# A change to a kernel

A Trainium2 kernel in raw Bass. Each change is traced through the code before it is run; then its result is given, and at the end why.

## The inputs

From the reference program:

~~~python
D_MODEL = 2048
BATCH = 1
SEQ = 1024
DEPTH = 1
DEC_BATCH = 8
DEC_SEQ = 16
PAST_LEN = 2048
CHUNK = 64
D_MIX = D_MODEL
D_GROUP = D_MIX // 4
ATT_HEADS = 8
ATT_DH = D_GROUP // ATT_HEADS
BAND = 8
REL_CLIP = 128
ML_HEADS = 4
ML_DH = D_GROUP // ML_HEADS
CONV_W = 3
S5_GROUP_CH = 16
S5_GROUPS = D_GROUP // S5_GROUP_CH
S5_STATE = 64
NORM_EPS = 1e-6
SPLITS = (D_GROUP,) * 4 + (D_GROUP,) * 5 + (2 * ML_HEADS,) + (D_GROUP,) * 4 + (D_GROUP,) * 2
D_IN = 15 * D_GROUP + 2 * ML_HEADS
kernel_name = "hybrid_streaming_encoder_step"
~~~

The reference program's inputs, by name, type and shape:

~~~text
x_prompt: float32 [1, 1024, 2048]
x_sample: float32 [8, 16, 2048]
cache_attn_k: float32 [1, 8, 512, 8, 64]
cache_attn_v: float32 [1, 8, 512, 8, 64]
state_mlstm_C: float32 [1, 8, 4, 128, 128]
state_mlstm_n: float32 [1, 8, 4, 128]
state_mlstm_m: float32 [1, 8, 4]
state_conv: float32 [1, 8, 2, 512]
state_s5_re: float32 [1, 8, 32, 64]
state_s5_im: float32 [1, 8, 32, 64]
norm_g: float32 [1, 2048]
w_in: float32 [1, 2048, 7688]
w_out: float32 [1, 2048, 2048]
attn_rel_bias: float32 [1, 8, 257]
mlstm_b_if: float32 [1, 8]
conv_w: float32 [1, 3, 512]
s5_A_re: float32 [1, 32, 64]
s5_A_im: float32 [1, 32, 64]
s5_log_dt: float32 [1, 32]
s5_B_re: float32 [1, 32, 64, 16]
s5_B_im: float32 [1, 32, 64, 16]
s5_C_re: float32 [1, 32, 16, 64]
s5_C_im: float32 [1, 32, 16, 64]
s5_D: float32 [1, 512]
s5_w_glu: float32 [1, 512, 512]
s5_b_glu: float32 [1, 512]
final_norm_g: float32 [2048]
~~~

## The kernel

This version passes the check below. Parts that the changes do not touch are left out, as marked.

~~~python
import concourse.bass as bass
from concourse import mybir
from contextlib import ExitStack
D = 2048
NP, NSTR, DT = 1024, 8, 16
NS = NSTR * DT
NT = NP + NS
TT = NT // 128
KT = D // 128
GC = NT // 3
BAND_KEYS = 640
SK = 512 + DT
LC = 8
NCP = NP // LC
NCS = NS // LC
NC = NCP + NCS
# ... lines 17 to 27 left out
NTILES = 60
def encoder_program(nc, x_all, x_t, w_in_t, w_gate, w_out_t, g_in, g_out, bias_p, bias_s, b_if, m_init,
# ... lines 30 to 38 left out
    AX = mybir.AxisListType.X
    ds = bass.ds
    def dram(name, shape):
        return nc.dram_tensor(name, shape, F, kind="Internal").ap()
    uT = dram("u_scratch", [NTILES, 128, NT])
# ... lines 44 to 49 stand in the diff
            return top.enter_context(nc.semaphore(name))
        def sb(stack, name, shape, dt=F):
            return stack.enter_context(nc.sbuf_tensor(name, shape, dt))
# ... lines 53 to 73 left out
        ident = sb(top, "ident", [128, 128])
# ... lines 75 to 81 left out
        PW = sb(top, "PW", [128, 2, LC + 1, 16])
        E1 = sb(top, "E1", [128, 2, 16])
        s5k = sb(top, "s5k", [128, 3, 16])
        G = top.enter_context(nc.psum_tensor("G", [128, 3, 512], F))
        X = top.enter_context(nc.psum_tensor("X", [128, 5, 512], F))
# ... lines 87 to 156 left out
        sk = sb(st3, "sk", [128, 4, NS])
        sv = sb(st3, "sv", [128, 4, NS])
# ... lines 159 to 179 stand in the diff
        WT = sb(st5, "WT", [128, 4, 128])
        wsk = sb(st5, "wsk", [128, 4, 128])
        vn1 = sb(st5, "vn1", [128, 4, 129])
        hn = sb(st5, "hn", [128, 4, 128])
        moz = sb(st5, "moz", [128, 2, 4, 128])
        md = sb(st5, "md", [128, 2, 4])
# ... lines 186 to 191 stand in the diff
        EM = sb(st5m, "EM", [128, 4, 128])
        CT = sb(st5m, "CT", [128, 4, 129])
        yb = sb(st5m, "yb", [128, 4, 128])
        st5m.close()
# ... lines 196 to 202 stand in the diff
        st5f.close()
        st5.close()
        st6 = ExitStack()
        gl = sb(st6, "gl", [128, 4, NT])
# ... lines 207 to 272 left out
        s5_in = sem("s5_in")
# ... lines 274 to 277 left out
        ab_done = sem("ab_done")
        vt5_mm = sem("vt5_mm")
        k5_mm = sem("k5_mm")
# ... lines 281 to 292 stand in the diff
        d_done = sem("d_done")
        vn_mm, kn_mm, st_mm = (sem(n) for n in ("vn_mm", "kn_mm", "st_mm"))
# ... lines 295 to 305 left out
        zero_done = sem("zero_done")
        tq_in, c_in = sem("tq_in"), [sem("c_in0"), sem("c_in1")]
        ct_in, n_in_ct = [sem("ct_in0"), sem("ct_in1")], sem("n_in_ct")
        qm_done, wkm_done = sem("qm_done"), sem("wkm_done")
        tp_done, cu_mm, cn_mm = sem("tp_done"), sem("cu_mm"), sem("cn_mm")
# ... lines 311 to 316 left out
        wsm_done = sem("wsm_done")
# ... lines 318 to 362 left out
            return cv[:, f % 2] if f < 3 else cv[:, 2]
        def conv_read(f):
# ... lines 365 to 370 stand in the diff
            def __call__(self, ins):
                self.count += 1
                ins.then_inc(self.on, 1)
                self.eng.wait_ge(self.on, self.base + self.count)
# ... lines 375 to 404 left out
        def _(sp):
# ... lines 406 to 408 left out
            def store_u(T, j, evacs=None):
                sp.wait_ge(evac_done, evacs or 3 * T + j + 4)
                if isinstance(T, int) and T <= T_SU(3, 0):
                    sp.dma_start(uT[T].rearrange("p (i n) -> p i n", i=LC)[:, :, GC // LC * j:GC // LC * (j + 1)],
                                 ev[:, j].rearrange("p (i n) -> p i n", i=LC)).then_inc(u_stored[j], 16)
                else:
                    sp.dma_start(uT[T, :, GC * j:GC * j + GC], ev[:, j]).then_inc(u_stored[j], 16)
# ... lines 416 to 503 left out
            def attention(i, last):
                sp.wait_ge(ay_stored, 16 * i + 16)
                stored(4 + 4 * i + 3)
                sp.dma_start(az[:, :], uT[7 + 4 * i, :, 0:NP]).then_inc(z_in, 16)
                for g in range(8):
                    gemms(8 + 4 * i, g, 8, 4)
                    if g == 3 and last:
                        for n, dst in ((2, sv), (1, sk)):
                            sp.dma_start(dst[:, :, :], uT[T_ATT(0, n):T_ATT(3, n) + 1:4, :, NP:NT].rearrange("i p n -> p i n")).then_inc(ss_in, 16)
# ... lines 513 to 521 left out
            sp.wait_ge(s5c, S5_PREP)
# ... lines 523 to 531 left out
            for n, dst in ((0, sq), (3, sz)):
                sp.dma_start(dst[:, :, :], uT[T_ATT(0, n):T_ATT(3, n) + 1:4, :, NP:NT].rearrange("i p n -> p i n")).then_inc(ab_in, 16)
            sp.dma_start(sbias[:, :], bias_s).then_inc(ab_in, 16)
            def streams(i, last):
                for s in range(2):
# ... lines 537 to 541 left out
                    sp.dma_start(kv_new[i, s], uT[5 + 4 * i + s, :, 512:NT]).then_inc(kv_out, 16)
# ... lines 543 to 546 left out
            sp.wait_ge(sy_done, 9)
            for i in range(4):
# ... lines 549 to 564 stand in the diff
                             rows[:, :, ds(c * 128, 128)].rearrange("k h n -> (k h) n").unsqueeze(0).broadcast_to([128, 8, 128])).then_inc(mq_in[s], 16)
                for n, heads in enumerate((uT[20:24], uT[24:31:2], uT[25:32:2])):
# ... lines 567 to 594 stand in the diff
                else:
# ... lines 596 to 603 stand in the diff
                for s in range(2):
                    c = 2 * i + s
                    sp.wait_ge(my_done, c + 2)
                    for n in range(2):
                        sp.dma_start(moz[:, n], uT[32 + n:42 + n:3, :, ds(c * 128, 128)].rearrange("h p n -> p h n")).then_inc(mo_in, 16)
# ... lines 609 to 612 left out
                    sp.dma_start(yT[4:8, :, ds(c * 128, 128)].rearrange("h p n -> p h n"), yb[:, :, :]).then_inc(my_stored, 16)
# ... lines 614 to 618 left out
            for n in range(2):
                sp.dma_start(moz[:, n], uT[32 + n:42 + n:3, :, NP:NT].rearrange("h p n -> p h n")).then_inc(tq_in, 16)
# ... lines 621 to 624 left out
            sp.dma_start(cnat[:, 0], c_init[0]).then_inc(c_in[0], 16)
            sp.dma_start(ct8[0][:, :, 0:128], c_init_t[0]).then_inc(ct_in[0], 16)
            sp.dma_start(cnat[:, 1], c_init[1]).then_inc(c_in[1], 16)
            sp.dma_start(ct8[1][:, :, 0:128], c_init_t[1]).then_inc(ct_in[1], 16)
            for h in range(4):
# ... lines 630 to 634 left out
                sp.dma_start(c_stream[h], cnat[:, h % 2]).then_inc(c_out[h % 2], 16)
                if h < 2:
# ... lines 637 to 639 left out
                    sp.dma_start(cnat[:, h], c_init[h + 2]).then_inc(c_in[h], 16)
# ... lines 641 to 645 left out
            sp.dma_start(yT[4:8, :, NP:NT].rearrange("h p n -> p h n"), hn[:, :, :]).then_inc(my_stored, 16)
# ... lines 647 to 802 left out
        def _(pe):
            mm = nc.tensor.matmul
            tr = nc.tensor.transpose
# ... lines 806 to 826 left out
            def spread_rstd(p):
                bank = (None, X[:, 3], X[:, 4], G[:, 1])[p]
# ... lines 829 to 838 left out
            def gate_products(kk, j):
                gs_ = slice(GC * j, GC * j + GC)
                bank = X[0:16, min(j, 1), 0:GC]
# ... lines 842 to 886 left out
            def scores(i, g):
# ... lines 888 to 891 left out
                first = ak[:, 128 * k0:128 * k0 + min(n, 512)]
# ... lines 893 to 901 left out
            def attention(i, last_pair):
# ... lines 903 to 908 left out
                for g in range(8):
# ... lines 910 to 922 left out
                    for h in range(2):
                        for t in range(nk):
                            bk, c0 = pslot(h, t)
# ... lines 926 to 943 left out
            with pe.Fori(0, 4) as i:
                for s in range(2):
# ... lines 946 to 970 left out
                    tr(X[0:DT, 3, 0:128], sS[:, 512:SK], ident[:, :]).then_inc(pt_mm, 1)
# ... lines 972 to 987 left out
                    tr(X[:, 2, 0:128], sO, ident[:, :]).then_inc(so_mm, 1)
# ... lines 989 to 1041 stand in the diff
                waits()
                for h in range(4):
                    last = tr(X[:, 3, 128 * h:128 * h + 128], qkv[2][:, h], ident[:, :])
# ... lines 1045 to 1051 left out
            with pe.Fori(0, 4) as i:
                for s in range(2):
                    c = 2 * i + s
                    def waits():
                        pe.wait_ge(t1_done, 15)
# ... lines 1057 to 1095 left out
            for h in range(4):
# ... lines 1097 to 1103 left out
                for b in (0, 2, 4, 6, 1, 3, 5, 7):
                    pair = slice(32 * (b // 2), 32 * (b // 2) + 32)
# ... lines 1106 to 1118 stand in the diff
            pe.wait_ge(cu_done, 4)
            for h in range(4):
                last = tr(X[:, 1, 128 * h:128 * h + 128], hn[:, h], ident[:, :])
# ... lines 1122 to 1158 left out
        def _(act):
# ... lines 1160 to 1175 left out
            def spread_rstd(p):
                bank = (None, X[:, 3], X[:, 4], G[:, 1])[p]
# ... lines 1178 to 1268 left out
            def attention(i, last_pair):
                for src, dst in ((k_cache, k_shift), (v_cache, v_shift)):
                    act.dma_start(dst[ds(2 * i, 2)].rearrange("b r n -> r b n"),
                                  src[ds(2 * i, 2), DT:512, :].rearrange("b r n -> r b n")).then_inc(outs_done, 16)
                act.wait_ge(tp_mm, 9 * i + 2)
                fn(avn[:, :, :].rearrange("p a n -> p (a n)"), X[:, 3:5, :].rearrange("p a n -> p (a n)"), ACT.Copy).then_inc(tp_evac, 1)
# ... lines 1275 to 1296 left out
            with act.Fori(0, 4) as i:
                for s in range(2):
                    b = 2 * i + s
                    act.wait_ge(vt_mm, b + 1)
                    fn(vnew[:, :], X[0:DT, 4], ACT.Copy).then_inc(vt_ev, 1)
# ... lines 1302 to 1304 left out
                    fn(sPT[:, :], X[:, 2], ACT.Copy).then_inc(pt_ev, 1)
                    fn(sPN[:, :], X[0:DT, 3, 0:128], ACT.Copy).then_inc(pt_ev, 1)
                    scale = (128 ** -0.5, 1.0)[s]
                    evac(24 + 2 * i + s, 1, 0, ACT.Copy, scale)
                    act.wait_ge(so_mm, 2 * b + 4)
                    fn(sO, X[:, 4, 0:128], ACT.Copy).then_inc(pt_ev, 1)
                    evac(24 + 2 * i + s, 1, 1, ACT.Copy, scale)
# ... lines 1312 to 1326 stand in the diff
                    c = 2 * i + s
                    evacs(44 + 2 * i, 3 * s, 6, [COPY, SILU])
                    act.wait_ge(vn_mm, c + 1)
                    fn(vn1[:, :, 0:128], X[:, 3].rearrange("p (h n) -> p h n", h=4), ACT.Copy).then_inc(vn_done, 1)
# ... lines 1331 to 1339 left out
            fn(vn1[:, :, 0:128], X[:, 3].rearrange("p (h n) -> p h n", h=4), ACT.Copy).then_inc(vn_done, 1)
# ... lines 1341 to 1343 left out
            act.wait_ge(wsm_done, 1)
# ... lines 1345 to 1355 left out
            def evac_conv(T, j, after):
                act.wait_ge(bank_full, 3 * T + j + 4)
                act.wait_ge(zero_done, after)
                fn(cv[:, 2, GC * j:GC * j + GC], G[:, j, 0:GC], ACT.Copy).then_inc(evac_done, 1)
            for j in range(3):
                evac_conv(T_CF(3, 0), j, conv_read(2))
            def high_y(t, ps):
                for p in ps:
# ... lines 1364 to 1368 left out
                    fn(ypart(yhi, p), yraw(p), ACT.Copy).then_inc(yhi_done, 1)
# ... lines 1370 to 1415 left out
        def _(dve):
            v = nc.vector
            tt, stt, tsc, cp = v.tensor_tensor, v.scalar_tensor_tensor, v.tensor_scalar, v.tensor_copy
            MUL, ADD, SUB, MAX, MIN = ALU.mult, ALU.add, ALU.subtract, ALU.max, ALU.min
# ... lines 1420 to 1425 left out
            def spread(t):
                rstd(t)
                dve.wait_ge(rstd_done, t + 1)
                tsc(diag[:, t % 3], ident[:, :], stat[:, 3, t:t + 1], None, MUL).then_inc(diag_done, 1)
# ... lines 1430 to 1586 left out
            def add_max(i, g):
# ... lines 1588 to 1600 left out
                v.reduce_max(ast[:, g % 2, 0:2], aS[:, g % 2, :, 0:n], AX, negate=True).then_inc(s_max, 1)
# ... lines 1602 to 1629 left out
            v.memset(qblk[:, :, :], 0.0).then_inc(zero_done, 1)
            dve.wait_ge(zero_done, 1)
            with dve.Fori(0, 4) as i:
                for s in range(2):
                    b = 2 * i + s
                    bs = ds(b * DT, DT)
                    cp(svb[:, :, :], sv[:, :, bs]).then_inc(kq_done, 1)
                    cp(skn[:, :, :], sk[:, :, bs]).then_inc(kq_done, 1)
                    dve.wait_ge(ab_in, 112)
                    cp(qblk[0:64, :, 0:DT], sq[0:64, :, bs]).then_inc(kq_done, 1)
                    cp(qblk[64:128, :, DT:2 * DT], sq[64:128, :, bs]).then_inc(kq_done, 1)
# ... lines 1641 to 1643 left out
                    v.reduce_max(sst[:, 0:1], sS[:, :], AX, negate=True).then_inc(ss_max, 1)
# ... lines 1645 to 1647 left out
                    tsc(sS[:, :], sS[:, :], sst[:, 2:3], None, MUL).then_inc(ss_p, 1)
                    dve.wait_ge(so_mm, 2 * b + 5)
# ... lines 1650 to 1677 stand in the diff
                m = 1
# ... lines 1679 to 1725 stand in the diff
                for V, e in ((Va, Ex[0]), (Vb, Ex[1])):
                    c5(tt(V[:, :, 0:3], X5[:, :, :, 0:NCP], e[:, :, 0:3], MUL))
                    c5(tt(V[:, 0, 3], X[:, 2, 0:NCP], e[:, 0, 3], MUL))
                    for half in range(2):
                        n = slice(64 * half, 64 * half + 64)
                        c5(tt(V[:, 1, 3, n], X[:, half, 3 * NC:3 * NC + 64], e[:, 1, 3, n], MUL))
                c5(tt(Va[:, 0], Va[:, 0], Vb[:, 1], SUB))
                c5(tt(Va[:, 1], Va[:, 1], Vb[:, 0], ADD))
                for n in range(2):
# ... lines 1735 to 1741 stand in the diff
                c5(tt(Va, Vb, Ex[1], MUL))
                c5(tt(after[:, 0], after[:, 0], Va[:, 1], ADD))
                c5(tt(after[:, 1], after[:, 1], Va[:, 0], SUB))
# ... lines 1745 to 1747 left out
                for step in range(2):
# ... lines 1749 to 1755 left out
                    c5(tt(dst[:, 1, 3], SX[:, 0, 1, 3], X[:, 1, 3 * NC + 64 + step:3 * NC + 80:2], ADD))
                    last = tt(dst[:, :, 0:3], SX[:, 0, :, 0:3], X5[:, :, :, NCP + step:NC:2], ADD)
                    if step == 0:
# ... lines 1759 to 1765 stand in the diff
            def ml_gates(c, s, mask):
                for h in range(4):
                    last = stt(EM[:, h], bc[:, s, 0, h], col[:, ds(c, 1), 2, h], mask[:, :], ADD, ADD)
# ... lines 1769 to 1777 left out
            def ml_norm(c, d2, h_out):
# ... lines 1779 to 1787 left out
                tt(h_out.rearrange("p (a h) n -> p a h n", a=2), P[:, :, :, 0:128],
                   inv.unsqueeze(3).broadcast_to([128, 2, 2, 128]), MUL).then_inc(hn_done, 1)
# ... lines 1790 to 1815 left out
            k = Chain(dve, zero_done, 4)
            k(v.memset(qm[:, :], 0.0))
# ... lines 1818 to 1834 stand in the diff
                dve.wait_ge(c_in[s], 16 * (h // 2) + 16)
                tt(cnat[:, s], cnat[:, s], dec[:, h, 8:16].unsqueeze(2).broadcast_to([128, NSTR, 128]), MUL).then_inc(cdec, 1)
# ... lines 1837 to 1845 stand in the diff
            dve.wait_ge(tp_done, 4)
            ml_norm(8, md, hn[:, :, :])
# ... lines 1848 to 1851 left out
            def glu(f):
# ... lines 1853 to 1858 left out
                tt(zn, zn, gsg[:, :].rearrange("p (i n) -> p n i", i=LC), MUL).then_inc(gy_done, 1)
# ... lines 1860 to 1873 left out
            def low_y(t, ps):
                for p in ps:
                    dve.wait_ge(yhi_done, 4 * t + p + 1)
                    tt(ypart(ylo, p), yraw(p), ypart(yhi, p).bitcast(F), SUB).then_inc(ylo_done, 1)
            def low_w(t, c, kh):
                for p in range(4 * kh, 4 * kh + 4):
                    dve.wait_ge(ohi_done, 32 * t + 8 * c + p + 1)
                    sl = (slice(None), slice(2 * (p % 4), 2 * (p % 4) + 2))
                    tt(olo[kh][sl], orw[:, p % 4], ohi[kh][sl].bitcast(F), SUB).then_inc(olo_done, 1)
# ... lines 1883 to 1887 left out
            def last_tile_first_columns(a):
                dve.wait_ge(oq_done, 31 + a)
                v.reduce_sum(fst[:, a, 4:5], fst[:, a, 0:3], AX).then_inc(ms_done, 1)
# ... lines 1891 to 1910 left out
            for t in range(3):
                for c in range(4):
# ... lines 1913 to 1917 left out
                    for a in range(3):
                        dve.wait_ge(ob_mm, 12 * t + 3 * c + a + 2)
                        cs = slice(512 * c, 512 * c + 512)
                        tt(xo[:, a, cs], outbank(c, a), xo[:, a, cs], ADD).then_inc(xa_done, 1)
                        if c == 3 and t == 2:
                            last_tile_norm(a)
                        elif c == 3:
                            n = 3 * t + a
                            dve.wait_ge(oq_done, 12 * t + 10 + a)
                            v.reduce_sum(fst[:, a, 4:5], fst[:, a, 0:4], AX).then_inc(ms_done, 1)
# ... lines 1928 to 1942 left out
S5_CUTS = ((0, 8, 10, 18, 18), (0, 4, 6, 15, 18), (0, 4, 6, 15, 18), (0, 4, 6, 15, 18))
LOW_BEHIND = 2
# ... lines 1945 to 1952 stand in the diff
         ("conv_p", (4, 128, 2)), ("conv_s", (4, 128, NSTR, 2)), ("s5_last", (128, 2, 16, 9))]
def kernel(**inputs):
    import numpy as np
# ... lines 1956 to 1964 left out
    for names, tile in ((("su",), T_SU), (("aq", "ak", "av", "az"), T_ATT), (("mq",), T_MQ), (("mk", "mv"), T_KV),
                        (("mo", "mz", "sz"), T_S5), (("cc", "cz"), T_CE), (("cx", "cb"), T_CF)):
        for kind, n in enumerate(names):
            for i in range(4):
                c0 = start[n] + 128 * i
# ... lines 1970 to 1975 left out
    bias_p = np.where(hidden[None], np.float32(NEG), rb[:, idx]).astype(np.float32)
    q, j = np.arange(DT)[:, None], np.arange(SK)[None, :]
# ... lines 1978 to 1993 stand in the diff
        "bias_p": bias_p, "bias_s": bias_s,
        "b_if": a["mlstm_b_if"][0].reshape(2, 4).T, "m_init": a["state_mlstm_m"][0].T,
        "k_cache": a["cache_attn_k"][0].reshape(NSTR, 512, 512),
        "k_cache_t": a["cache_attn_k"][0].reshape(NSTR, 512, 4, 128).transpose(0, 3, 2, 1), "v_cache": a["cache_attn_v"][0].reshape(NSTR, 512, 512),
        "c_init": a["state_mlstm_C"][0].transpose(1, 2, 0, 3), "c_init_t": a["state_mlstm_C"][0].transpose(1, 3, 0, 2), "n_init": a["state_mlstm_n"][0].transpose(2, 1, 0),
        "conv_w": a["conv_w"][0].reshape(3, 4, 128).transpose(2, 0, 1),
# ... lines 2000 to 2007 stand in the diff
    }
    nc = bacc.Bacc("TRN2", target_bir_lowering=False, num_devices=1, dynamic_dma_scratch_size=256)
    arrays = {k: np.ascontiguousarray(v) for k, v in arrays.items()}
# ... lines 2011 to 2028 left out
~~~

## The check

Each version is built for the chip and then run in the instruction-level simulator with its race detector on. The run must end, and the outputs must be finite and agree with the reference within bounds. A version can fail by a data race, a semaphore race, a deadlock, NaN or inf, wrong values, a read of memory that it has not written, or a refusal by the build. The simulator fills memory that was never written with NaN and refuses most reads of bytes that still belong to an earlier tile. The race detector takes semaphore waits and drains, with what follows from them, as order. Queue order serves between TensorE's matmuls and transposes, except in the row-tile case below; on another engine it does not order a compute instruction's write after an earlier compute instruction's read, whatever the distance. It also counts as data races, when nothing orders them, two engines on one PSUM bank and 32-partition quadrant, reads included; two matmuls from different row tiles of one tiling mode into one bank and quadrant; and two Pool instructions in which different Q7 cores both read or both write the same 16 partitions, the cores being counted from each operand's start partition. A wait on an engine's compute instruction covers its earlier compute instructions. Most reads of SBUF or PSUM bytes last written under another tensor's name are refused, padding included.

## Change 1, to the kernel above

~~~diff
--- before.py
+++ after.py
@@ -44,6 +44,7 @@
     yT = dram("y_scratch", [KT, 128, NT])
     rows = dram("gate_rows", [2, 4, NT])
     gS5 = dram("s5_gelu", [4, 128, LC * NC])
+    kd = dram("s5_kernels", [8, 16, 15 * 16])
     top = ExitStack()
     with top:
         def sem(name):
@@ -159,21 +160,24 @@
         sO = sS[:, 0:128]
         st3.close()
         st4 = ExitStack()
-        u4 = [sb(st4, f"u4{st}", [128, LC, NC]) for st in (0, 1, 3)]
-        AC = sb(st4, "AC", [128, 2, 4, LC, 32])
-        VT = sb(st4, "VT", [128, 2, LC, 128])
-        T1 = VT[:, :, :, :].rearrange("p r t n -> p (r t n)")[:, 0:NT]
-        Kt = sb(st4, "Kt", [128, 2, 4, 32])
+        Bb = sb(st4, "Bb", [128, 2, 4, 32])
+        Kpad = sb(st4, "Kpad", [128, 2, 15 * 16])
+        u8 = sb(st4, "u8", [128, 8, NC])
+        Wc = sb(st4, "Wc", [128, 2, 4, LC + 1, 16])
+        Vt = sb(st4, "Vt", [128, 2, 4, LC, 16])
+        VT = sb(st4, "VT", [128, 2, 4, 128])
+        Tz = sb(st4, "Tz", [128, 8, 128])
+        T1 = sb(st4, "T1", [128, 8, NC])
         E5 = sb(st4, "E5", [128, 2, 4, NCP + 1])
         XS = sb(st4, "XS", [128, 2, 4, NC])
-        u4.insert(2, XS[:, :, :, :].rearrange("p r s n -> p (r s) n"))
-        wq = sb(st4, "wq", [128, 2, 4, 32])
-        BC = sb(st4, "BC", [128, 2, 2, 4, 32])
+        BC = sb(st4, "BC", [128, 2, 2, 4, 16])
+        w5 = sb(st4, "w5", [128, 4 * (LC + 1) * 16])
         s0 = sb(st4, "s0", [128, 2, 4, 8])
-        wqf = wq[:, :, :, :].rearrange("p t s c -> p (t s c)")
-        dD = wqf[0:32, 0:128]
-        SX = wqf[:, 0:128].rearrange("p (o r s n) -> p o r s n", o=2, r=2, s=4)
-        FO = wqf[:, 128:200].rearrange("p (r s n) -> p r s n", r=2, s=4)
+        dD = sb(st4, "dD", [128, 2, 16])
+        SX = sb(st4, "SX", [128, 2, 2, 4, 8])
+        FO = sb(st4, "FO", [128, 2, 4, 9])
+        Va = Vt[:, :, :, :, :].rearrange("p r s t c -> p r s (t c)")
+        Vb = VT[:, :, :, :]
         st4.close()
         st5 = ExitStack()
         q2 = sb(st5, "q2", [128, 4, 128])
@@ -186,6 +190,7 @@
         nin = sb(st5, "nin", [128, 4, NSTR])
         nout = sb(st5, "nout", [128, 4, NSTR])
         wsm = sb(st5, "wsm", [128, 4, NSTR])
+        wsp = sb(st5, "wsp", [128, 4, 2])
         st5m = ExitStack()
         mqkv = sb(st5m, "mqkv", [128, 2, 3, 4, 128])
         bc = sb(st5m, "bc", [128, 2, 2, 4, 128])
@@ -196,7 +201,7 @@
         st5f = ExitStack()
         ct8 = [sb(st5f, "ct80", [128, NSTR, 129])]
         qm = sb(st5f, "qm", [128, NSTR * (128 + DT)])
-        wkm = sb(st5f, "wkm", [128, NSTR, 128])
+        wkm = sb(st5f, "wkm", [128, 2, 128])
         cnat = sb(st5f, "cnat", [128, 2, NSTR, 128])
         sb(st5f, "place_of_CT", [128, 1404])
         ct8.append(sb(st5f, "ct81", [128, NSTR, 129]))
@@ -281,12 +286,11 @@
         vt5_ev = sem("vt5_ev")
         k5_ev = sem("k5_ev")
         x5_mm = sem("x5_mm")
-        u4_in = [sem(f"u4_in{st}") for st in range(4)]
+        u8_in, kd_out, tz_in = sem("u8_in"), sem("kd_out"), sem("tz_in")
         ca_done = sem("ca_done")
         xs_done = sem("xs_done")
         y5_mm = sem("y5_mm")
         t1_done = sem("t1_done")
-        toep_mm = sem("toep_mm")
         g5_stored = sem("g5_stored")
         mq_in = [sem("mq_in0"), sem("mq_in1")]
         mo_in = sem("mo_in")
@@ -365,6 +369,18 @@
             return 6 + 12 * f + 5
         def outbank(c, a):
             return X[:, a] if c % 2 == 0 else G[:, a]
+        def pair_bank(r):
+            return (X[:, 0, 0:256], X[:, 1, 0:256], X[:, 4, 256:512])[r]
+        def head_rows(a):
+            return slice(64 * a, 64 * a + 64)
+        def input_places(ri, st):
+            if st < 3:
+                return ((ri, NC * st, slice(0, NC)),)
+            if ri == 0:
+                return ((2, 0, slice(0, NC)),)
+            return ((0, 3 * NC, slice(0, 64)), (1, 3 * NC, slice(64, NC)))
+        def output_place(st, a):
+            return X[:, 3 + a, NC * st:NC * st + NC] if st < 3 else X[:, 1 + a, 0:NC]
         class Chain:
             def __init__(self, eng, on, base=0):
                 self.eng, self.on, self.base, self.count = eng, on, base, 0
@@ -549,16 +565,29 @@
                 sp.dma_start(yT[i, :, NP:NT], sz[:, i]).then_inc(ay_stored, 16)
             sp.wait_ge(ay_stored, 144)
             sp.wait_ge(so_mm, 19)
-            def load_u4(f, st):
-                for g in range(4):
-                    sp.dma_start(u4[st][32 * g:32 * g + 32, g:LC, :],
-                                 uT[f, 32 * st:32 * st + 32].rearrange("p (i n) -> p i n", i=LC)[:, 0:LC - g, :]).then_inc(u4_in[st], 16)
+            def load_u8(f):
+                for t in range(LC):
+                    sp.dma_start(u8[16 * t:16 * t + 16, :, :],
+                                 uT[f].rearrange("(h c) (i n) -> i c h n", h=8, i=LC)[LC - 1 - t]).then_inc(u8_in, 16)
+            def load_toeplitz(f):
+                sp.wait_ge(k5_ev, f + 1)
+                for st in range(4):
+                    sp.dma_start(kd[2 * st:2 * st + 2].rearrange("a c n -> c a n"),
+                                 Kpad[32 * st:32 * st + 16, :, :]).then_inc(kd_out, 16)
+                sp.wait_ge(kd_out, 64 * f + 64)
+                for t in range(LC):
+                    sp.dma_start(Tz[16 * t:16 * t + 16, :, :],
+                                 kd.rearrange("h c n -> c h n")[:, :, 16 * t:16 * t + 128]).then_inc(tz_in, 16)
+            def store_gelu(f):
+                for t in range(LC):
+                    sp.dma_start(gS5[f].rearrange("(h c) (i n) -> i c h n", h=8, i=LC)[t],
+                                 T1[16 * t:16 * t + 16, :, :]).then_inc(g5_stored, 16)
             def load_bc(f):
                 sp.dma_start(BC[:, 0], s5_b[:, :, ds(4 * f, 4), :]).then_inc(bc_in, 16)
                 sp.dma_start(BC[:, 1], s5_c[:, :, ds(4 * f, 4), :]).then_inc(bc_in, 16)
             def load_s0(f):
                 sp.dma_start(s0[:, :, :, :], s5_s0[:, :, ds(4 * f, 4), :]).then_inc(s5_in, 16)
-                sp.dma_start(dD, s5_d[:, ds(4 * f, 4), :].rearrange("c s n -> c (s n)")).then_inc(s5_in, 16)
+                sp.dma_start(dD[:, :, :], s5_d[:, f]).then_inc(s5_in, 16)
             def load_chunk(c, s):
                 sp.wait_ge(my_done, c + 1)
                 sp.dma_start(bc[:, s].rearrange("p k h n -> p (k h) n"),
@@ -567,28 +596,26 @@
                     sp.dma_start(mqkv[:, s, n], heads[:, :, ds(c * 128, 128)].rearrange("h p n -> p h n")).then_inc(mq_in[s], 16)
             def s5(f, last):
                 sp.wait_ge(t1_done, 3 * f + 3)
-                load_u4(f, 2)
+                load_u8(f)
                 gemms(32 + 3 * f, 0, S5_CUTS[f], 3)
                 gemms(32 + 3 * f, 1, S5_CUTS[f], 3)
+                load_toeplitz(f)
                 for n, (t, kh, j) in enumerate(gemm_segs(2, S5_CUTS[f], 3)):
                     if n == 2 and not last:
-                        sp.wait_ge(ca_done, f + 2)
+                        sp.wait_ge(ab_done, f + 1)
                         load_bc(f + 1)
-                        sp.wait_ge(toep_mm, f + 1)
-                        for st in (0, 1, 3):
-                            load_u4(f + 1, st)
                     gemm(32 + 3 * f + t, kh, j)
                 sp.wait_ge(xs_done, f + 2)
-                sp.dma_start(s5_last[:, :, ds(4 * f, 4), :], FO).then_inc(g5_stored, 16)
+                sp.dma_start(s5_last[:, :, ds(4 * f, 4), :], FO[:, :, :, :]).then_inc(g5_stored, 16)
                 if not last:
                     load_s0(f + 1)
                 sp.wait_ge(t1_done, 3 * f + 6)
-                sp.dma_start(gS5[f], T1).then_inc(g5_stored, 16)
+                store_gelu(f)
                 if last:
                     first, *others = gemm_segs(3, S5_CUTS[f], 3)
                     gemm(32 + 3 * f + first[0], first[1], first[2])
-                    sp.wait_ge(g5_stored, 144)
-                    sp.wait_ge(y5_mm, 12)
+                    sp.wait_ge(g5_stored, 592)
+                    sp.wait_ge(y5_mm, 8)
                     load_chunk(0, 0)
                     for t, kh, j in others:
                         gemm(32 + 3 * f + t, kh, j)
@@ -596,8 +623,6 @@
                     gemms(32 + 3 * f, 3, S5_CUTS[f], 3)
             load_bc(0)
             load_s0(0)
-            for st in (0, 1, 3):
-                load_u4(0, st)
             for f in range(4):
                 s5(f, f == 3)
             def mlstm(i):
@@ -989,53 +1014,40 @@
             for f in range(4):
                 gemms(32 + 3 * f, 0, S5_CUTS[f], 3)
                 pe.wait_ge(sy_done, 9)
+                pe.wait_ge(t1_done, 3 * f + 3)
+                pe.wait_ge(ca_done, f + 2)
+                for ri in range(2):
+                    for st in range(4):
+                        for a in range(2):
+                            last = mm(X[32 * st:32 * st + 32, 3 + a, 0:128], Bb[head_rows(a), ri, st],
+                                      Wc[head_rows(a), ri, st, 0:LC].rearrange("p j c -> p (j c)"), start=(ri == 0), stop=(ri == 1))
+                last.then_inc(k5_mm, 1)
                 pe.wait_ge(ab_done, f + 1)
-                pe.wait_ge(t1_done, 3 * f + 3)
                 for ri in range(2):
-                    for hf in range(2):
-                        for st in range(4):
-                            last = tr(X[:, 2 * ri + hf, 128 * st:128 * st + 128],
-                                      AC[:, ri, st, 4 - 4 * hf:8 - 4 * hf].rearrange("p t c -> p (t c)"), ident[:, :])
-                        last.then_inc(vt5_mm, 1)
-                for st in range(4):
-                    for t in range(LC):
-                        o = X[32 * (t % 4):32 * (t % 4) + 32, 4, 128 * (t // 4) + 32 * st:128 * (t // 4) + 32 * st + 32]
-                        mm(o, AC[:, 0, st, t], BC[:, 1, 0, st], start=True, stop=False)
-                        last = mm(o, AC[:, 1, st, t], BC[:, 1, 1, st], start=False, stop=True)
-                last.then_inc(k5_mm, 1)
+                    for st in range(4):
+                        last = tr(X[:, ri, 128 * st:128 * st + 128], Vt[:, ri, st].rearrange("p t c -> p (t c)"), ident[:, :])
+                    last.then_inc(vt5_mm, 1)
                 gemms(32 + 3 * f, 1, S5_CUTS[f], 3)
-                pe.wait_ge(vt5_ev, 4 * f + 4)
-                pe.wait_ge(k5_ev, f + 1)
-                for st in range(4):
-                    pe.wait_ge(u4_in[st], 64 * f + 64)
-                    for ri in range(2 if st < 3 else 1):
-                        for hf in range(2):
-                            mm(X[:, ri, NC * st:NC * st + NC] if st < 3 else X[:, 2, 0:NC], VT[:, ri, 4 * hf + st], u4[st][:, 3 + 4 * hf, :],
-                               start=(hf == 0), stop=(hf == 1))
-                for half in range(2):
-                    n = slice(64 * half, 64 + 80 * half)
-                    for hf in range(2):
-                        mm(X[:, half, 3 * NC:3 * NC + n.stop - n.start], VT[:, 1, 4 * hf + 3], u4[3][:, 3 + 4 * hf, n],
-                           start=(hf == 0), stop=(hf == 1))
-                for bk, c0, i0, i1 in Y5_BANKS:
-                    for hf in range(2):
-                        a = max(i0, 4 * hf)
-                        if a < i1:
-                            for st in range(4):
-                                last = mm(X[32 * st:32 * st + 32, bk, c0 + NC * (a - i0):c0 + NC * (i1 - i0)], Kt[:, hf, st],
-                                          u4[st][:, a - 4 * hf:i1 - 4 * hf, :].rearrange("p a n -> p (a n)"), start=(hf == 0), stop=False)
-                    if bk == 2:
-                        last.then_inc(x5_mm, 1)
-                last.then_inc(toep_mm, 1)
+                pe.wait_ge(vt5_ev, 2 * f + 2)
+                pe.wait_ge(u8_in, 128 * f + 128)
+                for ri in range(2):
+                    for st in range(4):
+                        for bank, c0, n in input_places(ri, st):
+                            for a in range(2):
+                                last = mm(X[head_rows(a), bank, c0:c0 + n.stop - n.start], VT[:, ri, st, head_rows(a)],
+                                          u8[:, 2 * st + a, n], start=True, stop=True)
+                last.then_inc(x5_mm, 1)
                 gemms(32 + 3 * f, 2, S5_CUTS[f], 3)
-                pe.wait_ge(ca_done, f + 2)
                 pe.wait_ge(xs_done, f + 2)
-                for bk, c0, i0, i1 in Y5_BANKS:
-                    for i in range(i0, i1):
+                pe.wait_ge(tz_in, 128 * f + 128)
+                for group in ((0, 1, 2), (3,)):
+                    for st in group:
+                        for a in range(2):
+                            mm(output_place(st, a), Tz[:, 2 * st + a], u8[:, 2 * st + a], start=True, stop=False)
                         for ri in range(2):
-                            for st in range(4):
-                                last = mm(X[32 * st:32 * st + 32, bk, c0 + NC * (i - i0):c0 + NC * (i - i0) + NC],
-                                          AC[:, ri, st, i], XS[:, ri, st, :], start=False, stop=(i == i1 - 1 and ri == 1))
+                            for a in range(2):
+                                last = mm(output_place(st, a), Wc[head_rows(a), ri, st, 1:LC + 1].rearrange("p j c -> p (j c)"),
+                                          XS[head_rows(a), ri, st], start=False, stop=(ri == 1))
                     last.then_inc(y5_mm, 1)
                 gemms(32 + 3 * f, 3, S5_CUTS[f], 3)
             def ml_front(qkv, waits):
@@ -1106,13 +1118,15 @@
                     mm(o[pair], qm[:, 128 * b + 32 * (b // 2):128 * b + 32 * (b // 2) + 32], ct8[h % 2][:, b], start=(b % 2 == 0), stop=False)
                 mm(o, WT[:, h], vn1[:, h], start=False, stop=True).then_inc(tp_done, 1)
                 pe.wait_ge(wkm_done, h + 1)
-                for hf in range(2):
-                    last = mm(X[:, hf], vn1[:, h, 0:128],
-                              wkm[:, 4 * hf:4 * hf + 4].rearrange("p b k -> p (b k)"), start=True, stop=True)
-                last.then_inc(cu_mm, 1)
                 if h:
                     pe.wait_ge(n_done, h)
                 mm(X[:, 4, 0:NSTR], wsk[:, h], wsm[:, h], start=True, stop=True).then_inc(cn_mm, 1)
+                for r in range(4):
+                    two = slice(32 * r, 32 * r + 32)
+                    places = ((X[:, 2, 258:386], 0, 1), (X[:, 3, 258:386], 1, 2)) if r == 3 else ((pair_bank(r), 0, 2),)
+                    for place, e0, e1 in places:
+                        last = mm(place, vn1[two, h, 0:128], wkm[two, e0:e1].rearrange("p e k -> p (e k)"), start=True, stop=True)
+                last.then_inc(cu_mm, 1)
                 pieces(HEAD_AT + 3 * h + 1, HEAD_AT + 3 * h + 3)
             pieces(TURN_AT, TURN_AT + 1)
             pe.wait_ge(hn_done, 10)
@@ -1312,15 +1326,17 @@
                     evac(24 + 2 * i + s, 1, 2, ACT.Copy, scale)
             for f in range(4):
                 evacs(32 + 3 * f, 0, S5_CUTS[f], [SIGM, SILU, SILU])
-                for e in range(4):
-                    act.wait_ge(vt5_mm, 4 * f + e + 1)
-                    fn(VT[:, e // 2, 4 * (e % 2):4 * (e % 2) + 4].rearrange("p a n -> p (a n)"), X[:, e],
-                       ACT.Copy).then_inc(vt5_ev, 1)
+                for ri in range(2):
+                    act.wait_ge(vt5_mm, 2 * f + ri + 1)
+                    fn(VT[:, ri].rearrange("p s n -> p (s n)"), X[:, ri], ACT.Copy).then_inc(vt5_ev, 1)
                 evacs(32 + 3 * f, 1, S5_CUTS[f], [SIGM, SILU, SILU])
                 evacs(32 + 3 * f, 2, S5_CUTS[f], [SIGM, SILU, SILU])
-                for bk, c0, i0, i1 in Y5_BANKS:
-                    act.wait_ge(y5_mm, 3 * f + bk - 1)
-                    fn(T1[:, NC * i0:NC * i1], X[:, bk, c0:c0 + NC * (i1 - i0)], ACT.Gelu_apprx_tanh).then_inc(t1_done, 1)
+                by_head = T1[:, :, :].rearrange("p (s a) n -> p s a n", a=2)
+                act.wait_ge(y5_mm, 2 * f + 1)
+                for a in range(2):
+                    fn(by_head[:, 0:3, a], X[:, 3 + a, 0:3 * NC].rearrange("p (s n) -> p s n", s=3), ACT.Gelu_apprx_tanh).then_inc(t1_done, 1)
+                act.wait_ge(y5_mm, 2 * f + 2)
+                fn(by_head[:, 3], X[:, 1:3, 0:NC], ACT.Gelu_apprx_tanh).then_inc(t1_done, 1)
                 evacs(32 + 3 * f, 3, S5_CUTS[f], [SIGM, SILU, SILU])
             with act.Fori(0, 4) as i:
                 for s in range(2):
@@ -1650,28 +1666,23 @@
                     o = X[:, 2, 0:128].rearrange("p (h n) -> p h n", h=4)
                     tt(sz[0:64, :, bs], o[0:64, :, 0:DT], sz[0:64, :, bs], MUL)
                     tt(sz[64:128, :, bs], o[64:128, :, DT:2 * DT], sz[64:128, :, bs], MUL).then_inc(sy_done, 1)
-            for st in (0, 1, 3):
-                for g in range(1, 4):
-                    last = v.memset(u4[st][32 * g:32 * g + 32, 0:g, :], 0.0)
-            last.then_inc(zero_done, 1)
+            v.memset(Bb[:, :, :, :], 0.0)
+            v.memset(Kpad[:, :, :], 0.0).then_inc(zero_done, 1)
             dve.wait_ge(zero_done, 2)
-            Va = VT[:, 0].rearrange("p (a b) n -> p a b n", a=2)
-            Vb = VT[:, 1].rearrange("p (a b) n -> p a b n", a=2)
-            We = VT[:, 1, 4:8].rearrange("p (r a) (b n) -> p r (a b) n", r=2, b=2)
             with dve.Fori(0, 4) as f:
                 c5 = Chain(dve, s5c, S5_PREP + f * S5_STEPS)
                 st4s = ds(4 * f, 4)
                 dve.wait_ge(bc_in, 32 * f + 32)
                 c5(tsc(BC[:, 1, 1], BC[:, 1, 1], -1.0, None, MUL))
-                Bb = [VT[:, 1, 1 + n].rearrange("p (s c) -> p s c", s=4) for n in range(2)]
-                w = VT[:, 1, 3].rearrange("p (s c) -> p s c", s=4)
-                co_re, co_im = (s5k[:, n, st4s].unsqueeze(2).broadcast_to([128, 4, 32]) for n in (1, 2))
-                c5(tt(Bb[0], BC[:, 0, 0], co_re, MUL))
+                w = w5[:, 0:64].rearrange("p (s c) -> p s c", s=4)
+                Bs = [Bb[:, n, :, 0:16] for n in range(2)]
+                co_re, co_im = (s5k[:, n, st4s].unsqueeze(2).broadcast_to([128, 4, 16]) for n in (1, 2))
+                c5(tt(Bs[0], BC[:, 0, 0], co_re, MUL))
                 c5(tt(w, BC[:, 0, 1], co_im, MUL))
-                c5(tt(Bb[0], Bb[0], w, SUB))
-                c5(tt(Bb[1], BC[:, 0, 1], co_re, MUL))
+                c5(tt(Bs[0], Bs[0], w, SUB))
+                c5(tt(Bs[1], BC[:, 0, 1], co_re, MUL))
                 c5(tt(w, BC[:, 0, 0], co_im, MUL))
-                c5(tt(Bb[1], Bb[1], w, ADD))
+                c5(tt(Bs[1], Bs[1], w, ADD))
                 c5(v.memset(E5[:, 0, :, 0:1], 1.0))
                 c5(v.memset(E5[:, 1, :, 0:1], 0.0))
                 c5(cp(E5[:, :, :, 1], E1[:, :, st4s]))
@@ -1679,47 +1690,34 @@
                 while m < NCP:
                     a, b = slice(1, m + 1), slice(m + 1, 2 * m + 1)
                     mul = [E5[:, n:n + 1, :, m:m + 1].broadcast_to([128, 2, 4, m]) for n in range(2)]
-                    w = We[:, :, :, 0:m]
+                    w = w5[:, 0:512].rearrange("p (r s n) -> p r s n", r=2, s=4)[:, :, :, 0:m]
                     c5(tt(E5[:, :, :, b], E5[:, :, :, a], mul[0], MUL))
                     c5(tt(w, E5[:, :, :, a], mul[1], MUL))
                     c5(tt(E5[:, 0, :, b], E5[:, 0, :, b], w[:, 1], SUB))
                     c5(tt(E5[:, 1, :, b], E5[:, 1, :, b], w[:, 0], ADD))
                     m *= 2
                 dve.wait_ge(t1_done, 3 * f + 3)
-                dve.wait_ge(g5_stored, 32 * f + 16)
-                for g in range(1, 4):
-                    v.memset(u4[2][32 * g:32 * g + 32, 0:g, :], 0.0)
-                ACv = [AC[:, n].rearrange("p s t c -> p t s c") for n in range(2)]
-                full = [128, LC, 4, 32]
-                pw = [[PW[:, n, o:o + LC, st4s].unsqueeze(3).broadcast_to(full) for n in range(2)] for o in range(2)]
-                Bx = [x.unsqueeze(1).broadcast_to(full) for x in Bb]
-                w = VT[:, 0].rearrange("p t (s c) -> p t s c", s=4)
-                c5(tt(ACv[0], pw[0][0], Bx[0], MUL))
-                c5(tt(w, pw[0][1], Bx[1], MUL))
-                c5(tt(ACv[0], ACv[0], w, SUB))
-                c5(tt(ACv[1], pw[0][0], Bx[1], MUL))
-                c5(tt(w, pw[0][1], Bx[0], MUL))
-                tt(ACv[1], ACv[1], w, ADD).then_inc(ab_done, 1)
+                dve.wait_ge(g5_stored, 144 * f + 16)
+                def powers(out, count, x, more, less):
+                    full = [128, count, 4, 16]
+                    by_power = [out[:, n].rearrange("p s t c -> p t s c") for n in range(2)]
+                    pw = [PW[:, n, 0:count, st4s].unsqueeze(3).broadcast_to(full) for n in range(2)]
+                    xs = [y.unsqueeze(1).broadcast_to(full) for y in x]
+                    w = w5[:, 0:64 * count].rearrange("p (s t c) -> p t s c", s=4, t=count)
+                    c5(tt(by_power[0], pw[0], xs[0], MUL))
+                    c5(tt(w, pw[1], xs[1], MUL))
+                    c5(tt(by_power[0], by_power[0], w, more))
+                    c5(tt(by_power[1], pw[0], xs[1], MUL))
+                    c5(tt(w, pw[1], xs[0], MUL))
+                    return tt(by_power[1], by_power[1], w, less)
+                powers(Wc, LC + 1, [BC[:, 1, n] for n in range(2)], ADD, SUB).then_inc(ca_done, 1)
+                dve.wait_ge(ca_done, f + 2)
+                powers(Vt, LC, Bs, SUB, ADD).then_inc(ab_done, 1)
+                dve.wait_ge(s5_in, 32 * f + 48)
+                dve.wait_ge(k5_mm, f + 1)
+                cp(Kpad[:, :, 8 * 16:15 * 16], X[:, 3:5, 16:128])
+                tt(Kpad[:, :, 7 * 16:8 * 16], X[:, 3:5, 0:16], dD[:, :, :], ADD).then_inc(k5_ev, 1)
                 dve.wait_ge(ab_done, f + 1)
-                dve.wait_ge(k5_mm, f + 1)
-                c5(cp(Kt[:, :, :, :].rearrange("p h s c -> p (h s c)"), X[:, 4, 0:256]))
-                dve.wait_ge(s5_in, 32 * f + 48)
-                tt(Kt[0:32, 0].rearrange("p s c -> p (s c)"), X[0:32, 4, 0:128], dD, ADD).then_inc(k5_ev, 1)
-                dve.wait_ge(k5_ev, f + 1)
-                Cx = [BC[:, 1, n] for n in range(2)]
-                def add_product(out, m, op):
-                    for t in range(0, LC, 2):
-                        im = PW[:, 1, 1 + t:3 + t, st4s].unsqueeze(3).broadcast_to([128, 2, 4, 32])
-                        c5(tt(wq[:, :, :, :], im, Cx[m].unsqueeze(1).broadcast_to([128, 2, 4, 32]), MUL))
-                        last = tt(out[:, t:t + 2], out[:, t:t + 2], wq[:, :, :, :], op)
-                        if t < LC - 2:
-                            c5(last)
-                    return last
-                c5(tt(ACv[0], pw[1][0], Cx[0].unsqueeze(1).broadcast_to(full), MUL))
-                c5(tt(ACv[1], pw[1][0], Cx[1].unsqueeze(1).broadcast_to(full), MUL))
-                c5(add_product(ACv[0], 1, ADD))
-                add_product(ACv[1], 0, SUB).then_inc(ca_done, 1)
-                dve.wait_ge(ca_done, f + 2)
                 dve.wait_ge(x5_mm, f + 1)
                 X5 = X[:, 0:2, 0:3 * NC].rearrange("p r (s n) -> p r s n", s=3)
                 Ex = [E5[:, n:n + 1, :, 0:NCP].broadcast_to([128, 2, 4, NCP]) for n in range(2)]
@@ -1735,7 +1733,6 @@
                     for st in range(4):
                         r8 = s5k[:, 0, ds(4 * f + st, 1)]
                         c5(v.tensor_tensor_scan(Vb[:, n, st], r8.broadcast_to([128, NCP]), Va[:, n, st], 0.0, MUL, ADD))
-                dve.wait_ge(toep_mm, f + 1)
                 after = XS[:, :, :, 1:NCP + 1]
                 c5(v.memset(XS[:, :, :, 0:1], 0.0))
                 c5(tt(after, Vb, Ex[0], MUL))
@@ -1759,7 +1756,7 @@
                         c5(last)
                 last.then_inc(xs_done, 1)
                 assert c5.count == S5_STEPS, c5.count
-            dve.wait_ge(g5_stored, 144)
+            dve.wait_ge(g5_stored, 592)
             for z in (v.memset(CT[:, :, :], 0.0), v.memset(vn1[:, :, 128:129], 1.0)):
                 z.then_inc(zero_done, 1)
             dve.wait_ge(zero_done, 4)
@@ -1818,17 +1815,19 @@
             tt(wsm[:, :, :], col[:, 8, 1].unsqueeze(2).broadcast_to([128, 4, NSTR]),
                bmask[:, :].unsqueeze(1).broadcast_to([128, 4, NSTR]), MUL).then_inc(wsm_done, 1)
             dve.wait_ge(wsm_done, 1)
+            v.reduce_sum(wsp[:, :, :], wsm[:, :, :].rearrange("p h (r e) -> p h e r", e=2), AX).then_inc(wsm_done, 1)
+            dve.wait_ge(wsm_done, 2)
             dve.wait_ge(q2_done, 9)
             dve.wait_ge(wk_done, 9)
             def spread_head(h):
                 if h:
-                    dve.wait_ge(cn_mm, h)
+                    dve.wait_ge(cu_mm, h)
                     dve.wait_ge(tp_done, h)
                 cp(ct8[h % 2][:, :, 128], nin[:, h]).then_inc(n_in_ct, 1)
                 cp(qm[:, :].rearrange("p (b n) -> p b n", b=NSTR)[:, :, 0:DT],
                    q2[:, h].rearrange("p (b n) -> p b n", b=NSTR)).then_inc(qm_done, 1)
-                tt(wkm[:, :, :], wsk[:, h:h + 1].broadcast_to([128, NSTR, 128]),
-                   wsm[:, h].unsqueeze(2).broadcast_to([128, NSTR, 128]), MUL).then_inc(wkm_done, 1)
+                tt(wkm[:, :, :], wsk[:, h:h + 1].broadcast_to([128, 2, 128]),
+                   wsp[:, h].unsqueeze(2).broadcast_to([128, 2, 128]), MUL).then_inc(wkm_done, 1)
             for h in range(4):
                 s = h % 2
                 spread_head(h)
@@ -1837,9 +1836,10 @@
                 tt(nout[:, h], nin[:, h], dec[:, h, 8:16], MUL).then_inc(cdec, 1)
                 dve.wait_ge(cdec, 2 * h + 2)
                 dve.wait_ge(cu_mm, h + 1)
-                for hf in range(2):
-                    cs = cnat[:, s, 4 * hf:4 * hf + 4].rearrange("p b k -> p (b k)")
-                    last = tt(cs, cs, X[:, hf], ADD)
+                first, third = (cnat[:, s, b:b + n].rearrange("p b k -> p (b k)") for b, n in ((0, 4), (4, 2)))
+                tt(first.rearrange("p (a n) -> p a n", a=2), first.rearrange("p (a n) -> p a n", a=2), X[:, 0:2, 0:256], ADD)
+                tt(third, third, pair_bank(2), ADD)
+                last = tt(cnat[:, s, 6:8], cnat[:, s, 6:8], X[:, 2:4, 258:386], ADD)
                 last.then_inc(cu_done, 1)
                 dve.wait_ge(cn_mm, h + 1)
                 tt(nout[:, h], nout[:, h], X[:, 4, 0:NSTR], ADD).then_inc(n_done, 1)
@@ -1945,8 +1945,7 @@
 TILE1_BEHIND, WEIGHTS_AT, SPREAD_AT = 9, (4, 9), (16, 12, 8)
 SQUARE_AT = ((12,), (6, 9, 12), (4, 9, 12))
 LAST_COLUMNS = (slice(0, 768), slice(768, 2048))
-S5_PREP, S5_STEPS = 56, 99
-Y5_BANKS = ((2, 144, 0, 2), (3, 0, 2, 5), (4, 0, 5, 8))
+S5_PREP, S5_STEPS = 56, 86
 _OUTS = [("y_all", (NT, D)), ("kv_new", (4, 2, 128, 640)), ("k_shift", (NSTR, 512 - DT, 512)),
          ("v_shift", (NSTR, 512 - DT, 512)), ("c_prompt", (4, 128, 128)), ("n_prompt", (128, 4)),
          ("m_last", (4, 16)), ("c_stream", (4, 128, NSTR, 128)), ("n_stream", (128, 4, NSTR)),
@@ -1978,16 +1977,14 @@
     bias_s = rb[:, np.clip(q + 512 - j, -128, 128) + 128].reshape(128, SK)
     def states(x):
         return x.reshape((16, 2, 64) + x.shape[2:]).transpose((1, 2, 0) + tuple(range(3, x.ndim + 1))).reshape((128, 16) + x.shape[2:])
-    def spread(x):
-        x = x.reshape(16, 2, 64, 16)
-        out = np.zeros((2, 64, 16, 32), np.float32)
-        out[0, :, :, 0:16] = x[:, 0].transpose(1, 0, 2)
-        out[1, :, :, 16:32] = x[:, 1].transpose(1, 0, 2)
-        return out.reshape(128, 16, 32)
+    def heads(x):
+        return x.reshape(16, 2, 64, 16).transpose(1, 2, 0, 3).reshape(128, 16, 16)
     def spread_d(x):
-        out = np.zeros((32, 16, 32), np.float32)
-        out[np.arange(32), :, np.arange(32)] = x.reshape(16, 32).T
-        return out
+        out = np.zeros((4, 32, 4, 2, 16), np.float32)
+        d = x.reshape(4, 4, 2, 16)
+        for c in range(16):
+            out[:, c, :, :, c] = d[:, :, :, c].transpose(1, 0, 2)
+        return out.reshape(128, 4, 2, 16)
     arrays = {
         "x_all": x_all, "x_t": x_all.reshape(3, GC, KT, 128).transpose(0, 3, 2, 1), "w_in_t": w_in_t, "w_gate": w_gate, "w_out_t": w_out_t,
         "g_in": a["norm_g"][0].reshape(KT, 128).T, "g_out": np.broadcast_to(a["final_norm_g"], (128, D)),
@@ -2000,8 +1997,8 @@
         "conv_buf": a["state_conv"][0].reshape(NSTR, 2, 4, 128).transpose(2, 3, 0, 1),
         "s5_par": np.stack([states(a["s5_A_re"][0]), states(a["s5_A_im"][0]),
                             states(np.broadcast_to(a["s5_log_dt"][0][:, None], (32, 64)))], axis=1),
-        "s5_b": np.stack([spread(a["s5_B_re"][0]), spread(a["s5_B_im"][0])], axis=1),
-        "s5_c": np.stack([spread(a["s5_C_re"][0].transpose(0, 2, 1)), spread(a["s5_C_im"][0].transpose(0, 2, 1))], axis=1),
+        "s5_b": np.stack([heads(a["s5_B_re"][0]), heads(a["s5_B_im"][0])], axis=1),
+        "s5_c": np.stack([heads(a["s5_C_re"][0].transpose(0, 2, 1)), heads(a["s5_C_im"][0].transpose(0, 2, 1))], axis=1),
         "s5_s0": np.stack([states(a["state_s5_re"][0].transpose(1, 2, 0)), states(a["state_s5_im"][0].transpose(1, 2, 0))], axis=1),
         "s5_d": spread_d(a["s5_D"][0]),
         "w_glu": a["s5_w_glu"][0].reshape(4, 128, 512).transpose(1, 0, 2), "b_glu": a["s5_b_glu"][0].reshape(4, 128).T,
~~~

### Trace

1. Hunks in order.
- DRAM scratch `kd` [8,16,240] is added.
- `st4`: new `Bb`, `Kpad`, `u8`, `Wc`, `Vt`, `Tz`, `w5`; `VT` shrinks; `T1`, `dD`, `SX`, `FO` become tensors of their own; `Va` views `Vt`, `Vb` views `VT`.
- `wsp` [128,4,2] is added; `wkm` shrinks to [128,2,128].
- `u8_in`, `kd_out`, `tz_in` replace `u4_in`; `toep_mm` goes.
- Helpers `pair_bank`, `input_places`, `output_place` map to banks of `X`; `head_rows` gives a slice of 64 rows.
- SP: `load_u8`, `load_toeplitz`, `store_gelu`; waits become `ab_done`, `g5_stored` 592, `y5_mm` 8.
- PE S5: kernel matmuls into `X[.,3+a,0:128]`, transposes into banks 0 and 1, input and output matmuls.
- PE mLSTM: four 32-row matmuls; `cn_mm` now precedes `cu_mm`.
- ACT: two copies, three Gelu.
- DVE: memsets, `powers`, `Kpad` fill, `wsp`, three adds into `cnat`.
- `S5_STEPS` 86; host layouts `heads`, `spread_d`.

2. `S5_STEPS`. Removed chain steps: 5 for the first product, 1 for the `Kt` copy, 2 products, 8 and 7 in the two `add_product` calls, 23 in all. Added: 5 per `powers`, 10. 99 − 23 + 10 = 86, which matches the assert.

3. Semaphore counts. `g5_stored` gains 16 (`s5_last`) plus 128 (`store_gelu`) per f, against 32 before. The old final 144 is 4·32 + 16, so the base is 16; the new final is 4·144 + 16 = 592. The DVE wait `144 * f + 16` gives 16, 160, 304, 448, each the full count of all earlier stores. `vt5_mm` and `vt5_ev` gain 2 per f, waits `2f+ri+1` and `2f+2`. `y5_mm` gains 2 per f, 8 at the end. `t1_done` still gains 3. `u8_in` and `tz_in` gain 128, `kd_out` 64 (4 DMAs). All agree.

4. Space. Per partition `st4` is now about 1024 + 1920 + 4608 + 4608 + 4096 + 4096 + 4096 + 4608 + 4128 + 4608 + 1024 + 2304 + 256 + 128 + 512 + 288 = 42304 bytes; the old set was 13824 + 8192 + 8192 + 1024 + 4128 + 4608 + 1024 + 2048 + 256 = 43296. It shrinks. In `st5f`, `wsp` moves things up 32 bytes and `wkm` loses 3072, so `ct81` moves down, together with `place_of_CT` of 5616 bytes. Whether it now overlaps `CT` depends on sizes in lines left out.

5. Kernel matmuls, row tiles. The inner loop is `for a in range(2)`: rows 0–63 write bank 3, rows 64–127 write bank 4, quadrant `st`. Each bank sees one row tile only. `start=(ri == 0)` clears bank × quadrant `st`, one group each. Columns 16:32 of `Bb` are zeroed by the memset before the `zero_done` wait, so partitions 32st+16..31 receive zeros. DVE reads banks 3 and 4 after `k5_mm`. `Bb` is rewritten at f+1 after DVE waited `k5_mm` f+1. No conflict here.

6. `Kpad`, `kd`, `Tz`. Columns 0:112 of `Kpad` come from the memset, 112:240 from the copy and add. `load_toeplitz` waits `k5_ev`, then `kd_out` in full, before reading `kd`. The largest window is 16·7 + 128 = 240, in bounds. The rewrite of `Kpad` at f+1 follows `t1_done` 3f+6, which follows `y5_mm`, `tz_in` and so `kd_out`. `Tz` and `u8` reloads follow the same chain.

7. Input matmuls. `VT[:, ri, st, head_rows(a)]` spans all 128 partitions with 64 columns: column tiles only. Banks 0, 1, 2 are written after `vt5_ev` 2f+2, so ACT's copies are done. For ri=1, st=3 the places are columns 432:496 and 432:512, inside the bank. DVE reads after `x5_mm`.

8. Output matmuls. For st=0: two K=128 matmuls into banks 3 and 4, then rows 0–63 into bank 3 and rows 64–127 into bank 4. `start=True` for st=1 clears the bits of bank 3 after group st=0 has issued all its matmuls; data stay. Within one tiling mode each bank has one row tile. st=3 uses banks 1 and 2 while ACT reads 3 and 4; `xs_done` f+2 covers DVE's reads of banks 0–2. DVE's `Kpad` reads of banks 3 and 4 are covered by the same wait.

9. mLSTM matmuls, tile by bank. r=0 (rows 0–31) writes bank 0, r=1 bank 1, r=2 (rows 64–95) `X[:, 4, 256:512]`, r=3 banks 2 and 3, columns 258:386. Within one head the four tiles use distinct banks, and the next head follows `wkm_done`, which follows `cu_mm`. The `cn_mm` matmul into bank 4 has K=128, another tiling mode, in queue order before r=2. `pe.wait_ge(n_done, h)` covers DVE's reads of the previous head.

10. Do the 32-row `qm` output groups clash with r=3? Those matmuls use all 128 rows and precede r=3 on the PE queue; their place `o` is defined in lines left out. `ml_norm` reads `P[:, :, :, 0:128]` after the loop, whose `cu_mm` waits cover r=3. Columns 258:386 lie past two 129-wide heads, which fits the index used but is not confirmed by printed lines.

11. DVE reads of bank 4. `tt(third, third, pair_bank(2), ADD)` follows `dve.wait_ge(cu_mm, h + 1)`; the increment sits on the last matmul, and the Trainium skill, "TensorE: Matmul & The Clock Gate", states that matmuls complete in program order. So all PE writes of head h are done. Does PE write banks 2 or 3 for head h+1 while DVE reads `X[:, 2:4, 258:386]`? The printed order on DVE is `spread_head(h)` at the top of each trip, after the adds of h−1 in program order, and its `qm_done`, `n_in_ct` increments come later than those adds. A wait on a later compute instruction covers that engine's earlier compute instructions; the PE waits before the `qm` matmuls are in lines left out. The final `tr` into bank 1 follows `cu_done` 4.

12. Same-engine neighbours. The three adds write disjoint slices of `cnat`. `powers(Vt…)` rewrites `w5` after `dve.wait_ge(ca_done, f + 2)`. `reduce_sum` into `wsp` sits between waits `wsm_done` 1 and 2. `wkm` is rewritten after `cu_mm` h. ACT's `wait_ge(wsm_done, 1)` is first met by the first increment; the second comes only after DVE waited for 1. `Va` overwrites `Vt` after `x5_mm`, which covers the transposes; `Vb` likewise. `Vt` at f+1 follows chained reads of `Va`. `load_bc(f + 1)` waits `ab_done`, after the last `BC` read.

13. Deadlock. `load_toeplitz` blocks SP on `k5_ev` after the segment 1 loads; PE reaches `k5_mm` after segment 0, and DVE needs `bc_in`, `s5_in`, `g5_stored`, all issued earlier. No cycle appears.

14. Values. `u8` partition block t holds time 7−t and `Vt` column t holds power t, correct for the chunk-end state. `Tz[16t+c, h, 16j+c']` is `Kpad` block t+j, power t+j−7 = j−(7−t), zero below, with D at power 0. `kd` index 2st+a matches `u8` head 2st+a. `wsp` sums a one-stream mask over r, leaving the weight at the stream's parity.

15. Weighing. No printed line gives a certain fault. The riskiest new accesses are the 32-row matmuls sharing banks 2, 3, 4 with other users, closed by `pe.wait_ge(n_done, h)` and `dve.wait_ge(cu_mm, h + 1)`. The shift of `ct81` and the unseen place of `o` remain open; a race there would be the likeliest failure. The forecast is a pass.

Verdict before the run: it passes the check (chance of passing: 62 in 100).

### Result

The version read memory that it had not written, or went out of bounds.

~~~text
RuntimeError: Attempt to read data for sbuf tensor CT (id: 104) accessed memory that's potentially conflicting with
  - ct81 (line 53, 
~~~

## Trying a fix

The message refuses a read of `CT`, id 104, because its bytes conflict with `ct81`; 53 belongs to the cut entry for `ct81`. Step 4 left this open, but the sizes are printed. From the common base, `mqkv`, `bc` and `EM` take 12288, 8192 and 2048 bytes: `CT` is 22528 to 24592, and `yb` ends at about 26640. In `st5f`, 4128 + 4608 + 4096 + 8192 + 5616 also gave 26640. Shrinking `wkm` to 1024 moves `ct81` to about 23568, inside `CT` and `yb`. `wsp` shifts both stacks alike. To put `ct81` back behind `yb`, the repair returns 3072 bytes, 768 floats. Placed after `wkm`, they also restore `cnat` from 9760 to 12832; enlarging `place_of_CT` would leave `cnat` over `mqkv`, against waits likely fitted to the old place.

~~~diff
--- before.py
+++ after.py
@@ -203,4 +203,5 @@
         qm = sb(st5f, "qm", [128, NSTR * (128 + DT)])
         wkm = sb(st5f, "wkm", [128, 2, 128])
+        sb(st5f, "rest_of_wkm", [128, 768])
         cnat = sb(st5f, "cnat", [128, 2, NSTR, 128])
         sb(st5f, "place_of_CT", [128, 1404])
~~~

`ct81` again starts at the end of `yb`, and `cnat` regains its old offset, so no `st5f` load reaches `CT` early. The peak exceeds that of the kernel before the change only by the 32 bytes of `wsp`. No count changes. The failing read comes in the mLSTM part, so the later 32-row matmuls and their bank waits may hide a second fault. A pass is more likely than not. Chance of passing: 77 in 100.

The patched version passed the check.

The run confirms that 768 floats after `wkm` remove the refusal; the patched version was not run on a chip. The patch cures the fault by ending the overlap, and adds no order. It gives up the 3072 bytes that the smaller `wkm` had freed, and keeps `wsp` and the 32-row matmuls. That a larger `place_of_CT` would work against waits on `cnat` is a guess at left-out lines.

## Why change 1 failed

The rule comes from the check: most reads of bytes last written under another tensor's name are refused.

`st5m.close()` precedes `st5f`, so both stacks use the same bytes. In the passing kernel the tensors before `ct81`, with the filler of 1404 floats, put `ct81` exactly at the end of `yb`. That hand-sized sum was the protection. The intruding write is likely `sp.dma_start(ct8[1][:, :, 0:128], c_init_t[1])`; the read of `CT` is in left-out lines, likely the store of the prompt state.

A chip would likely be harmed too (not run, and the read is not printed): the layout in the code puts `ct81` data in bytes that `CT` is later read from.

The trace in hindsight. Step 4 reached the place and left it open: "Whether it now overlaps `CT` depends on sizes in lines left out." That is false. `mqkv` and `bc` stand in the diff's context lines, `EM`, `CT` and `yb` in the kernel text, and all of `st5f` in the diff. Two sums from the shared base would have settled it, and the name `place_of_CT` pointed to them.

The remark that `wsp` "moves things up 32 bytes" has no bearing: it shifts both stacks alike.

Step 15 again says that the shift of `ct81` remains open, though the printed sizes settle that it overlaps `CT`. It is also wrong in expecting a race there: the check refuses such a read under the other name. Its two bank waits were not the fault, and the patched version passes with them unchanged.

Step 1 miscounts with "four 32-row matmuls": there are four row tiles but five matmuls per head, since r=3 issues two. This has no bearing on the failure. The counts in steps 2 and 3 and the `st4` sums recount correctly.

To carry over. When a tensor changes size in a stack that reuses a closed stack's SBUF, add up the offsets of both stacks, hand-sized fillers included. Check that every tensor whose offset or size changed either clears the older tensors or writes the bytes it shares with them only after the last reads of those bytes, with a wait or an explicit drain that orders it so.
